# A change to a kernel

A Trainium2 kernel in raw Bass. Each change is traced through the code before it is run; then its result is given, and at the end why.

## The inputs

From the reference program:

~~~python
D_MODEL = 1024
BATCH = 1
SEQ = 512
DEPTH = 1
D_MIX = D_MODEL
D_REC = D_MIX // 2
D_ATT = D_MIX - D_REC
N_LRU_BLOCKS = 8
LRU_BLOCK = D_REC // N_LRU_BLOCKS
LRU_C = 8.0
CONV_WIDTH = 4
HEAD_DIM = 64
N_HEADS = D_ATT // HEAD_DIM
DILATED_PATTERNS = ((128, 1), (512, 4), (2048, 16))
ROPE_THETA = 10000.0
NORM_EPS = 1e-6
NEG_INF = -1e30
D_IN_PROJ = 2 * D_REC + 4 * D_ATT
SPLIT_IDX = (D_REC, 2 * D_REC, 2 * D_REC + D_ATT, 2 * D_REC + 2 * D_ATT, 2 * D_REC + 3 * D_ATT)
GRID_W = 64
CTX_LEN = 256
N_BRANCH = 3
BRANCH_WIDTH = D_MODEL // 2
POOL_WINDOWS = (2, 4, 8, 16)
POOL_GROUPS = len(POOL_WINDOWS)
POOL_GROUP_DIM = BRANCH_WIDTH // POOL_GROUPS
DIFF_HEAD_DIM = 64
DIFF_HEADS = BRANCH_WIDTH // (2 * DIFF_HEAD_DIM)
DIFF_V_DIM = 2 * DIFF_HEAD_DIM
DIFF_QK_WIDTH = DIFF_HEADS * 2 * DIFF_HEAD_DIM
DIFF_V_WIDTH = DIFF_HEADS * DIFF_V_DIM
ROPE_AXIS_FREQS = DIFF_HEAD_DIM // 4
Q_BLOCK = 128
RWKV_HEAD = 64
RWKV_HEADS = BRANCH_WIDTH // RWKV_HEAD
DECAY_LORA = 64
def setup_inputs(seed=0):
    out = dict(first_inputs(seed))
    for name, value in second_inputs(seed + 1).items():
        if name != "x":
            out[name + "_2"] = value
    return out
def setup_inputs(seed=0):
    import zlib
    import numpy as np
    out = dict(_drawn_inputs(seed))
    spreads = {}
    factors = {'conv_b': 3.531,
     'b_rg_a': 8.0,
     'b_rg_x': 8.0,
     'norm1_g_2': 4.24,
     'norm2_g_2': 3.234,
     'pool_scale_2': 3.405,
     'q_norm_g_2': 8.0,
     'k_norm_g_2': 8.0,
     'lambda_qk_2': 4.548,
     'subln_g_2': 27.596,
     'decay_w2_2': 6.55,
     'aaa_a0_2': 2.711,
     'aaa_a2_2': 3.628,
     'k_k_2': 22.417,
     'k_a_2': 3.399,
     'gn_w_2': 43.028,
     'gn_b_2': 64.0}
    for name, (base, spread) in spreads.items():
        noise = np.random.default_rng([zlib.crc32(name.encode()), seed]).standard_normal(out[name].shape)
        drawn = base * np.exp(spread * noise) if base else spread * noise
        out[name] = jnp.asarray(drawn.astype(out[name].dtype))
    for name, factor in factors.items():
        out[name] = (out[name] * factor).astype(out[name].dtype)
    return out
~~~

## The kernel

This version passes the check below. Parts that the changes do not touch are left out, as marked.

~~~python
import math
from contextlib import ExitStack
import numpy as np
import concourse.bass as bass
from concourse import mybir
F = mybir.dt.float32
I32 = mybir.dt.int32
U32 = mybir.dt.uint32
ALU = mybir.AluOpType
ACT = mybir.ActivationFunctionType
AX = mybir.AxisListType.X
D = 1024
S = 512
# ... lines 14 to 19 left out
EPS = 1e-6
# ... lines 21 to 35 left out
CONST_SPEC = [
    ("ident", 128), ("ones", 128), ("blk64", 128), ("perm1", 128), ("perm2", 128), ("tri", 128),
# ... lines 38 to 58 left out
class Count:
    def __init__(self, sem):
        self.sem, self.n, self.at = sem, 0, {}
    def up(self, *name):
        self.n += 16
        self.at[name] = self.n
        return self.sem, 16
    def __getitem__(self, name):
        return self.sem, self.at.get(name if isinstance(name, tuple) else (name,), 0)
class Line:
    def __init__(self, sem, chain):
        self.sem, self.chain, self.at = sem, chain, {}
# ... lines 71 to 73 left out
    def wait_ge(self, *tokens):
        for sem, value in tokens:
            if value > self.seen.get(id(sem), 0):
                self.seen[id(sem)] = value
                self.e.wait_ge(sem, value)
    def then_inc(self, *name):
        if not self.chain:
            self.ins.then_inc(self.sem, 1)
            self.n += 1
        assert self.dry or self.at[name] == self.n, name
        assert not self.dry or name not in self.at, name
        self.at[name] = self.n
        return self
    def mark(self, *name):
        self.at[name] = self.n
    def last(self):
        return self.sem, self.n
    def __getitem__(self, name):
        name = name if isinstance(name, tuple) else (name,)
        return self.sem, self.at.get(name, 0) if self.dry else self.at[name]
# ... lines 94 to 112 left out
    def tt(self, out, a, b, op):
        self.begins()
        return self.ends(self.e.tensor_tensor(out, a, b, op))
    def ts(self, out, a, s1, s2, op0, op1=None):
        self.begins()
        if s2 is None:
            return self.ends(self.e.tensor_scalar(out, a, s1, None, op0))
        return self.ends(self.e.tensor_scalar(out, a, s1, s2, op0, op1))
    def stt(self, out, a, s, b, op0, op1):
        self.begins()
        return self.ends(self.e.scalar_tensor_tensor(out=out, in0=a, scalar=s, in1=b, op0=op0, op1=op1))
# ... lines 124 to 126 left out
    def rec(self, out, a):
        self.begins()
        return self.ends(self.e.reciprocal(out, a))
# ... lines 130 to 132 left out
    def red(self, out, a, op, negate=None):
        self.begins()
        return self.ends(self.e.tensor_reduce(out, a, AX, op, negate=negate))
# ... lines 136 to 150 left out
    def act(self, out, a, func, **kw):
        self.begins()
        return self.ends(self.e.activation(out, a, func, **kw))
    def mm(self, out, lhs, rhs, start, stop):
        return self.ends(self.e.matmul(out, lhs, rhs, start=start, stop=stop))
    def tr(self, out, a, ident):
        return self.ends(self.e.transpose(out, a, ident))
# ... lines 158 to 163 left out
    def take(self, ring, *name):
        i = self.turn.get(ring, 0)
        self.turn[ring] = i + 1
        banks = ring[i % len(ring)]
        banks = banks if isinstance(banks, tuple) else (banks,)
        tokens = [t for b in banks if self.who[b] is not None for t in self.freed.get(self.who[b], ())]
        for b in banks:
            self.who[b] = name
        if len(banks) == 1:
            self.place[name] = self.tile[:, banks[0], :]
        else:
            self.place[name] = self.tile[:, banks[0]:banks[-1] + 1, :].rearrange("p a b -> p (a b)")
        return tokens
    def __getitem__(self, name):
        return self.place[name if isinstance(name, tuple) else (name,)]
    def free(self, token, *name):
        self.freed[name] = (token,)
# ... lines 181 to 195 left out
    def get(self, w, dt=None, **dims):
        a = self.t[:, self.top:self.top + w]
        self.top += w
        assert self.top <= self.n, (self.top, self.n)
        if dt is not None:
            a = a.bitcast(dt)
        if dims:
            names = " ".join(dims)
            a = a.rearrange(f"p ({names}) -> p {names}", **dims)
        return a
def bc(ap, n):
    return ap.unsqueeze(2).broadcast_to([128, ap.shape[1], n])
def bm(ap, n):
    return ap.unsqueeze(1).broadcast_to([128, n, ap.shape[1]])
ALL8 = (0, 1, 2, 3, 4, 5, 6, 7)
MBANK = (7,)
GBANK = (5,)
BRBANK = (0, 1, 3, 4, 5, 7)
LBANK = (0, 1, 2, 3, 4, 5, 6)
# ... lines 215 to 224 stand in the diff
        self.bufs, self.counts = bufs, counts
        self.slot = {c: n % len(bufs) for n, c in enumerate(order)}
        self.before = {c: order[n - len(bufs)] for n, c in enumerate(order) if n >= len(bufs)}
    def buf(self, c):
        return self.bufs[self.slot[c]]
    def count(self, c):
        return self.counts[self.slot[c]]
    def landed(self, c):
        return self.count(c)["w", c]
MAIN_CHUNKS = [0, 1, 2, 3, 6, 7, 8, 9, 10, 11, 4, 5, *range(14, 24), 12, 13, 24, 25, *range(26, 34), *range(40, 45)]
# ... lines 235 to 272 left out
def steps(text):
    for s in text.split():
        name, at = (s.split(".") + [""])[:2]
        yield (name, *map(int, at), *[0] * (3 - len(at)))
def build(nc, T_):
# ... lines 278 to 292 left out
    with ctx:
        A_ = ctx.enter_context(nc.sbuf_tensor("arena", [128, NCOL], F))
        PSUM = ctx.enter_context(nc.psum_tensor("psum", [128, 8, 512], F))
        def sem(n):
            return ctx.enter_context(nc.semaphore(n))
        T, V, A, G, Y = Line(sem("s_pe"), False), Line(sem("s_dve"), True), Line(sem("s_act"), True), \
            Line(sem("s_pool"), True), Line(sem("s_sp"), False)
        ps = Psum(PSUM)
# ... lines 301 to 304 left out
        d_par, d_cst, d_x, d_bias, d_lnc, d_pos, d_wbd, d_na = [
            dma(n) for n in ("par", "cst", "x", "bias", "lnc", "pos", "wbd", "na")]
        d_mod = [dma(f"mod{i}") for i in range(3)]
        d_g1, d_n1, d_n3, d_tb, d_xd, d_br, d_rw, d_gn = [
            dma(n) for n in ("g1", "n1", "n3", "tb", "xd", "br", "rw", "gn")]
# ... lines 310 to 319 left out
        ar = Arena(A_, NCOL - 4096)
# ... lines 321 to 324 left out
        C = {n: cst[:, a:b] for n, (a, b) in CONSTS.items()}
        P = {n: par[:, a:b] for n, (a, b) in COLS.items()}
        ident, ones = C["ident"], C["ones"]
        mark0 = ar.top
        X, HT = ar.get(4096, t=4, d=1024), ar.get(4096, k=8, s=512)
# ... lines 330 to 332 left out
        bias = ar.get(14 * 128)
# ... lines 334 to 356 left out
        ar.top = base + 2048
# ... lines 358 to 361 left out
        PW, lqb, SUB = ar.get(512, g=4, d=128), ar.get(256), ar.get(512)
        mark3 = ar.top
        PP = ar.get(4 * 528, m=4, s=528)
        pt = [ar.get(528) for _ in range(2)]
        B0 = ar.get(2048, m=4, s=512)
        QD, KD, VD = ar.get(2048, m=4, s=512), ar.get(3072, m=4, s=768), ar.get(3072, t=6, s=512)
        tmd = [ar.get(512) for _ in range(4)]
        B1, st2 = ar.get(2048, m=4, s=512), ar.get(64)
        Pm2 = [ar.get(768) for _ in range(2)]
# ... lines 371 to 377 stand in the diff
        YS = ar.get(2048, t=4, s=512)
        W2, A2, G2 = ar.get(512), ar.get(512), ar.get(512)
        mk_top = ar.top
        MK = ar.get(NMASK)
        IRK, COEF, STG, ka1 = ar.get(32, m=4, h=8), ar.get(32, t=4, h=8), ar.get(64), ar.get(4)
        MM = {n: MK[:, a:b] for n, (a, b) in MASKS.items()}
        mark4 = ar.top
        PR, vt, kt = [ar.get(772) for _ in range(2)], [ar.get(768) for _ in range(2)], [ar.get(768) for _ in range(2)]
        m01 = ar.get(16)
        ar.top = mark4
# ... lines 388 to 426 left out
        c4 = lambda n: slice(128 * n, 128 * n + 128)
# ... lines 428 to 431 left out
        ar.top = b01_top
# ... lines 433 to 436 left out
        ar.top = mark2 + 10240
# ... lines 438 to 460 left out
        ar.top = mark2 + 4096
        ht3 = [ar.get(1024) for _ in range(2)]
        tt_ = [ar.get(512) for _ in range(2)]
        ar.top = mark2 + 8192
# ... lines 465 to 467 left out
        ar.top = keep
# ... lines 469 to 478 left out
        ar.top = mark2 + 7168
# ... lines 480 to 505 left out
        def modulation_columns(j):
            T.wait_ge(A["mr", j], d_cst["cst"], *ps.take(ALL8, "mc", j))
            T.tr(ps["mc", j][:, 0:128], mrow[j % 3], ident)
            T.then_inc("mc", j)
        def turn8(name, n, h, ring):
            for half in range(2):
                T.wait_ge(*ps.take(ring, name, n, half))
                b = ps[name, n, half]
                for q in range(4):
                    T.tr(b[:, c4(q)], h[:, c4(4 * half + q)], ident)
                T.then_inc(name, n, half)
        def turn8_act(name, n, dst, i):
            A.wait_ge(T[name, n, 0])
            A.act(dst[:, 0:4, c4(i)], q4(ps[name, n, 0]), ACT.Copy).then_inc(name, n, 0)
# ... lines 520 to 542 left out
        def pre_scalar():
            def row(j):
# ... lines 545 to 547 left out
                A.act(mrow[j % 3], ps["mr", j][:, 0:128], ACT.Copy).then_inc("mr", j)
# ... lines 549 to 552 left out
            for i in range(4):
                A.act(sq1, X[:, i, :], ACT.Square, accum_out=small1[:, i:i + 1])
            A.wait_ge(V["eps"])
            A.act(small1[:, 12:16], small1[:, 0:4], ACT.Sqrt, bias=eps[:, 0:1], scale=1.0 / D).then_inc("sq1")
# ... lines 557 to 562 left out
            for j in (2, 3):
# ... lines 564 to 566 left out
                for k in (4 * j - 7, 4 * j - 5):
                    A.act(HT[:, k, :], HT[:, k, :], ACT.Identity, scale=mods[:, 8 + k:9 + k], bias=mods[:, k:k + 1])
                A.then_inc("ht", j)
        def pre_vector():
# ... lines 571 to 575 left out
            V.zero(eps[:, 0:1], value=EPS)
# ... lines 577 to 583 left out
            V.rec(small1[:, 24:28], small1[:, 12:16])
# ... lines 585 to 591 left out
            for j in (2, 3):
                columns(j)
                o = mods[:, 4 * j:4 * j + 4]
                V.stt(o, o, 1.0, P["npre"][:, 4 * j - 8:4 * j - 4], ALU.add, ALU.mult).then_inc("gmod", j)
# ... lines 596 to 630 left out
        def proj1_scalar():
            for t, (c, m) in enumerate(PROJ1):
                if t == 1:
# ... lines 634 to 637 left out
                    A.act(lw[2], lw[1], ACT.Exp).then_inc("lw2")
# ... lines 639 to 641 left out
                if c == 6:
                    A.act(XA[:, m, 4:516], b, ACT.Copy).then_inc("xa", m)
# ... lines 644 to 646 left out
                elif c == 10:
                    A.wait_ge(V["yan"])
                    A.act(VN[:, m, :], b, ACT.Copy).then_inc("v1", m)
# ... lines 650 to 653 left out
        def proj1_vector():
# ... lines 655 to 677 left out
            for c in (c1, c2, c3):
                V.stt(ang, rk, -c, ang, ALU.mult, ALU.add)
# ... lines 680 to 710 left out
        def ada_vector(j):
            V.wait_ge(T["w", ada_chunk(j)], d_bias["bias"])
# ... lines 713 to 716 left out
            V.tt(mrow[j % 3], ps["ada", j][:, 0:128], bias[:, c4(j - 4)], ALU.add).then_inc("ada", j)
# ... lines 718 to 728 left out
        def lru_gpsimd():
            G.dma(nbb, T_["norm_att"].partition_broadcast(128), d_na.up("na"))
            G.dma(bias, T_["bias"], d_bias.up("bias"))
# ... lines 732 to 751 left out
        def lru_scalar(t):
            m = t - 1
            if 0 <= m < 4:
                r_, i_, a_, s_ = lru_sets[m]
                for j, (bn, dst) in enumerate((("b_a", r_), ("b_x", i_))):
                    A.wait_ge(T["gate", m, j])
                    A.act(dst, ps["gate", m, j], ACT.Sigmoid, bias=P[bn][:, m:m + 1])
                    ps.free(A.last(), "gate", m, j)
                A.wait_ge(V["lw"])
                A.act(a_, r_, ACT.Exp, scale=lw[7][:, m:m + 1])
                A.act(s_, r_, ACT.Tanh, scale=lw[6][:, m:m + 1]).then_inc("th", m)
            m = t - 2
            if 0 <= m < 4:
                s_ = lru_sets[m][3]
                A.wait_ge(V["ms", m])
                A.act(s_, s_, ACT.Sqrt).then_inc("ms", m)
            if t == 8:
                A.wait_ge(V["ya", 3])
                for m in range(4):
                    A.act(squares[m], XC[:, m, :], ACT.Square).then_inc("rsq", m)
            if t == 10:
                A.wait_ge(T["rs"])
                A.act(norm, ps["rs"], ACT.Sqrt, bias=eps[:, 0:1], scale=1.0 / 512).then_inc("rsr")
                ps.free(A.last(), "rs")
        def lru_start_vector():
            V.wait_ge(A["lw2"])
            V.ts(lw[3], lw[2], 2.0, None, ALU.add)
            V.rec(lw[3], lw[3])
# ... lines 780 to 785 left out
            V.stt(lw[5], lw[5], 2.0, lw[2], ALU.mult, ALU.mult)
            V.stt(lw[5], lw[0], 0.0, lw[5], ALU.max, ALU.add)
            V.ts(lw[6], lw[5], 8.0, None, ALU.mult)
            V.ts(lw[7], lw[5], -8.0, None, ALU.mult).then_inc("lw")
        def lru_vector(t):
            cw = P["conv_w"]
            if t < 4:
# ... lines 793 to 795 left out
                for k in (1, 2, 3):
                    V.stt(xc, XA[:, t, 1 + k:513 + k], cw[:, 4 * k + t:4 * k + t + 1], xc, ALU.mult, ALU.add)
                V.then_inc("xc", t)
            m = t - 2
            if 0 <= m < 4:
# ... lines 801 to 803 left out
                V.rec(r_, r_)
                V.stt(s_, s_, 2.0, r_, ALU.mult, ALU.mult).then_inc("ms", m)
# ... lines 806 to 813 left out
            if t == 11:
                V.wait_ge(A["rsr"])
                V.rec(norm, norm)
                for m in range(4):
                    V.stt(XC[:, m, :], XC[:, m, :], P["norm_rec"][:, m:m + 1], norm, ALU.mult, ALU.mult)
                V.then_inc("yan")
        IT1 = [(i, h) for i in range(4) for h in range(8)]
        def att_tensor():
# ... lines 822 to 829 left out
            for x in range(len(IT1) + 3):
                if x + 1 < len(IT1):
                    scores(x + 1)
                if 0 <= x - 2 < len(IT1):
                    i, h = IT1[x - 2]
                    T.wait_ge(A["p1", x - 2], *ps.take(ABANK, "pt1", x - 2))
                    for j in range(i + 1):
                        T.tr(ps["pt1", x - 2][:, c4(j)], Pb[(x - 2) % 3][:, c4(j)], ident)
# ... lines 838 to 852 left out
        def att_gated_tensor(i):
            T.wait_ge(V["yb", i], *ps.take(ABANK if i < 3 else YTBANK, "yt", i))
            for q in range(4):
                T.tr(ps["yt", i][:, c4(q)], YB[i % 2][:, c4(q)], ident)
            T.then_inc("yt", i)
        def att_scalar():
            for x in range(len(IT1) + 3):
                if x < len(IT1):
# ... lines 861 to 866 left out
                    A.act(Pb[x % 3][:, 0:n], Sb[x % 3][:, 0:n], ACT.Exp, bias=st1[:, 56 + x % 3:57 + x % 3],
                          accum_out=st1[:, a:a + 1]).then_inc("p1", x)
                if 0 <= x - 2 < len(IT1):
# ... lines 870 to 873 left out
                    A.act(PTb[(x - 2) % 2][:, 0:n], ps["pt1", x - 2][:, 0:n], ACT.Copy).then_inc("pt1", x - 2)
                    ps.free(A.last(), "pt1", x - 2)
                if x in (11, 19, 27, 34):
                    i = (x - 11) // 8 if x < 34 else 3
                    A.wait_ge(V["yg", i])
                    A.act(sqj, YB[i % 2], ACT.Square, accum_out=st1[:, 40 + i:41 + i])
                if x in (12, 20, 28, 34):
                    i = (x - 12) // 8 if x < 34 else 3
                    A.act(st1[:, 44 + i:45 + i], st1[:, 40 + i:41 + i], ACT.Sqrt, bias=eps[:, 0:1],
                          scale=1.0 / 512).then_inc("yr", i)
# ... lines 884 to 887 left out
        def att_vector():
            V.wait_ge(d_lnc["lnc"], d_na["na"])
            for x in range(len(IT1) + 3):
                if x % 3 == 0 and x:
                    ada_vector(x // 3 + 3)
                if x < len(IT1):
# ... lines 894 to 898 left out
                    V.stt(s[:, 0:n], ps["s1", x][:, 0:n], 0.125, LNC[:, o:o + n], ALU.mult, ALU.add)
                    ps.free(V.last(), "s1", x)
                    V.red(st1[:, 56 + x % 3:57 + x % 3], s[:, 0:n], ALU.max, negate=True).then_inc("m1", x)
                if x % 8 == 0 and x > 15:
                    att_gated_vector((x - 16) // 8)
                if 0 <= x - 3 < len(IT1) and IT1[x - 3][1] == 7:
# ... lines 905 to 907 left out
                    V.rec(ri, st1[:, 8 + 8 * (i % 2):16 + 8 * (i % 2)])
# ... lines 909 to 911 left out
                    V.tt(y.rearrange("p (h d) -> p h d", h=8), b.rearrange("p (h d) -> p h d", h=8), bc(ri, 64), ALU.mult)
# ... lines 913 to 915 left out
                if x in (14, 22, 30, 34):
# ... lines 917 to 919 left out
                    V.rec(st1[:, 48 + i:49 + i], st1[:, 44 + i:45 + i])
                    V.stt(y, y, st1[:, 48 + i:49 + i], nbb, ALU.mult, ALU.mult).then_inc("yb", i)
# ... lines 922 to 969 left out
        def out1_scalar():
            def rms(x, n):
                A.act(sq2, x, ACT.Square, accum_out=nst[:, n:n + 1])
                A.act(nst[:, 16 + n:17 + n], nst[:, n:n + 1], ACT.Sqrt, bias=eps[:, 0:1], scale=1.0 / D).then_inc("nst", n)
            A.wait_ge(T["pv1", 31], V["yb", 3])
            for i in range(4):
# ... lines 976 to 980 left out
                A.act(msb[i % 2][:, 0:512], ps["mix", i, 0], ACT.Copy).then_inc("mix", i)
# ... lines 982 to 991 left out
        def out1_vector():
            def normed(x, n, g, b):
                h, k = ht2[NORMS.index(n) % 2], NORMS.index(n)
                V.wait_ge(A["nst", n])
                V.rec(nst[:, 32 + n:33 + n], nst[:, 16 + n:17 + n])
                if k > 1:
                    V.wait_ge(T["f2", NORMS[k - 2], 1])
                V.stt(h, x, nst[:, 32 + n:33 + n], g, ALU.mult, ALU.mult)
# ... lines 1000 to 1002 left out
            for i in range(4):
# ... lines 1004 to 1012 left out
                V.rec(nst[:, 40 + i:41 + i], nst[:, 24 + i:25 + i])
                V.stt(mx, mx, nst[:, 40 + i:41 + i], G1, ALU.mult, ALU.mult)
                V.tt(X[:, i, :], X[:, i, :], mx, ALU.add).then_inc("x1", i)
                if i == 0:
                    V.wait_ge(d_n1["n1"], d_n3["gs1"])
                    V.stt(gs1, gs1, 1.0, n1, ALU.add, ALU.mult)
                    V.stt(gsc, gsc, 1.0, n1, ALU.add, ALU.mult)
# ... lines 1020 to 1031 left out
        raw_of = {"q": lambda m: tmd[2 * (m % 2)], "k": lambda m: tmd[2 * (m % 2)], "kc": lambda m: KD[:, m, 0:256]}
        sq_of = {"q": lambda m: tmd[2 * (m % 2) + 1], "k": lambda m: tmd[2 * (m % 2) + 1],
                 "kc": lambda m: tmd[2 * (m % 2)][:, 0:256]}
# ... lines 1035 to 1038 left out
        def proj2_gpsimd():
# ... lines 1040 to 1042 left out
            G.dma(SUB, T_["subln"].partition_broadcast(128), d_tb.up("sub"))
# ... lines 1044 to 1046 left out
        def proj2_tensor():
# ... lines 1048 to 1051 left out
            def normed(n, m):
                yield
                w = wide(n)
                T.wait_ge(A["sq", n, m], *ps.take(ALL8, "bs", n, m))
# ... lines 1056 to 1080 left out
        def proj2_scalar():
            def normed(n, m):
# ... lines 1083 to 1088 left out
                A.act(sq_of[n](m), ps["p2", n, m][:, 0:w], ACT.Square).then_inc("sq", n, m)
                yield
                A.wait_ge(T["bs", n, m])
                A.act(sq_of[n](m), ps["bs", n, m][:, 0:w], ACT.Sqrt, bias=eps[:, 0:1], scale=1.0 / 64).then_inc("rt", n, m)
# ... lines 1093 to 1095 left out
            for n, m in TILES2:
                if n == "pool":
                    A.wait_ge(T["p2", n, m], V["pz"])
                    A.act(PP[:, m, 8:520], ps["p2", n, m], ACT.Copy).then_inc("pool", m)
                    ps.free(A.last(), "p2", n, m)
                    late.step()
                    if m == 3:
                        A.wait_ge(V["lq"])
                        A.act(small[:, 42:44], small[:, 40:42], ACT.Exp).then_inc("lq")
                elif n == "v":
                    A.wait_ge(T["p2", n, m])
                    A.act(VD[:, m, :], ps["p2", n, m], ACT.Copy).then_inc("v2", m)
# ... lines 1108 to 1113 left out
        def proj2_vector():
# ... lines 1115 to 1133 left out
            def normed(n, m):
                w, raw, sq = wide(n), raw_of[n](m), sq_of[n](m)
                yield
                V.wait_ge(A["rt", n, m])
                V.rec(sq, sq)
                V.stt(raw, ps["p2", n, m][:, 0:w], P["qn" if n == "q" else "kn"], sq, ALU.mult, ALU.mult).then_inc("nrm", n, m)
# ... lines 1140 to 1143 left out
                o = QD[:, m, :] if n == "q" else KD[:, m, 256:768]
                V.tt(o, raw, RP["cos2"], ALU.mult)
                V.wait_ge(T["rot2", n, m])
                V.tt(sq, ps["rot2", n, m], RP["sin2"], ALU.mult)
                ps.free(V.last(), "rot2", n, m)
                V.tt(o, o, sq, ALU.add).then_inc("qk", n, m)
# ... lines 1150 to 1152 left out
            for n, m in TILES2:
# ... lines 1154 to 1157 left out
                if (n, m) == ("pool", 3):
# ... lines 1159 to 1162 left out
                    V.red(small[:, 40:41], lqb[:, 0:64], ALU.add)
                    V.red(small[:, 41:42], lqb[:, 128:192], ALU.add).then_inc("lq")
                    V.wait_ge(A["lq"])
                    V.tt(lamc, small[:, 42:43], small[:, 43:44], ALU.subtract)
                    V.ts(lamc, lamc, 0.8 - 0.6 * math.exp(0.0), None, ALU.add)
            late.drain()
            V.mark("end2")
        IT2 = [(i, h) for i in range(4) for h in range(4)]
        NX = len(IT2)
        LAM1 = 1.0 - (0.8 - 0.6 * math.exp(0.0))
# ... lines 1173 to 1184 stand in the diff
                    T.wait_ge(W.landed(30), *ps.take(FBANK, "p3", fi))
                for k in ks:
                    T.mm(ps["p3", fi], wk(30)[:, k, c4(fi)], hl(k), k == 0, k == 7)
                if ks[-1] == 7:
                    T.then_inc("p3", fi)
            T.wait_ge(V["end2"], A["end2"])
# ... lines 1191 to 1216 stand in the diff
            out(3)
            T.mark("end3")
# ... lines 1219 to 1261 stand in the diff
                V.wait_ge(T["tb", i])
                V.cp(B1[:, :, c4(i)], q4(ps["tb", i])).then_inc("b1", i)
                ps.free(V.last(), "tb", i)
            for x in range(NX + 5):
                if x < NX:
                    o = 4 * (x % 2)
                    for mp in range(2):
# ... lines 1269 to 1275 stand in the diff
                    V.wait_ge(A["e2", x - 1, 1])
                    V.rec(rc, st2[:, 8 + o:9 + o])
                    V.stt(rc, sum0(*IT2[x - 1]), lamc, rc, ALU.mult, ALU.mult)
# ... lines 1279 to 1298 stand in the diff
        has_c = lambda fi: fi not in (0, 1, 2, 3, 14)
        end3 = lambda: (T["end3"], V["end3"], A["end3"], d_br["b1"], d_xd["x"])
        GJ = [(n, m) for n in range(3) for m in range(8)]
        def gate_load(i):
            n, m, h_ = i // 16, i // 2 % 8, i % 2
            if i > 2:
                Y.wait_ge(T["gw", i - 3])
            src = T_["w"][34 + 2 * n + m // 4, :, 1024 * (m % 4) + 512 * h_:1024 * (m % 4) + 512 * h_ + 512]
            Y.dma(GP3[i % 3].rearrange("p k n -> p (k n)"), src, d_gw[i % 3].up(i))
# ... lines 1308 to 1318 left out
        def proj3_tensor():
            def values(fi):
                for hf in range(2):
                    T.wait_ge(V["sh", fi], *ps.take(ALL8, "vt", fi, hf))
                    for q in range(4 - 2 * hf):
                        T.tr(ps["vt", fi, hf][:, c4(q)], vt[fi % 2][:, c4(4 * hf + q)], ident)
# ... lines 1325 to 1327 left out
            def keys(m):
# ... lines 1329 to 1334 left out
            for c, m, fi in TILES3:
# ... lines 1336 to 1350 left out
                if 4 <= fi < 8:
                    late.pend.append(keys(fi - 4))
# ... lines 1353 to 1356 left out
        def proj3_scalar():
            def values(fi):
                for hf in range(2):
                    n = 4 - 2 * hf
                    A.wait_ge(T["vt", fi, hf])
                    A.act(VR[:, 4 * hf:4 * hf + n, c4(fi - 8)], ps["vt", fi, hf][:, 0:n * 128].rearrange("p (q s) -> p q s", q=n),
                          ACT.Copy)
# ... lines 1364 to 1366 left out
            def keys(m):
                A.wait_ge(V["kk0", m])
                A.act(kt[m % 2], KK[:, m, :], ACT.Square).then_inc("kq", m)
                yield
                for hf, (o, n) in enumerate(((0, 512), (512, 256))):
                    A.wait_ge(T["kb", m, hf])
                    A.act(kt[m % 2][:, o:o + n], ps["kb", m, hf][:, 0:n], ACT.Sqrt, bias=eps[:, 2:3])
# ... lines 1374 to 1377 left out
            for c, m, fi in TILES3:
                if fi > 1:
                    A.wait_ge(V["sh", fi - 2])
                if has_c(fi):
                    A.wait_ge(T["p3c", fi])
                    A.act(PR[fi % 2][:, 1:257], ps["p3c", fi][:, 0:256], ACT.Copy)
# ... lines 1384 to 1386 left out
                A.act(PR[fi % 2][:, 258:770], ps["p3", fi], ACT.Copy).then_inc("p3", fi)
                ps.free(A.last(), "p3", fi)
                if 4 <= fi < 8:
                    g = keys(fi - 4)
# ... lines 1391 to 1399 left out
        def proj3_vector():
            def keys(m):
# ... lines 1402 to 1406 left out
                V.rec(q_, q_)
                V.tt(kc, kc, q_, ALU.mult)
            V.wait_ge(*end3())
            V.tt(IRK, C["ind"].rearrange("p (m h) -> p m h", m=4), bc(P["r_k"], 8), ALU.mult)
# ... lines 1411 to 1417 left out
            for c, m, fi in TILES3:
# ... lines 1419 to 1433 left out
                for dst, o, n in ((dl, 258, 512), (dc, 1, 256)):
                    if dst is not None:
                        V.ts(dst, pr[:, o:o + n], m01[:, fi:fi + 1], None, ALU.mult)
                        V.stt(dst, pr[:, o - 1:o - 1 + n], P["mu0"][:, fi:fi + 1], dst, ALU.mult, ALU.add)
                        V.stt(dst, pr[:, o + 1:o + 1 + n], P["mu1"][:, fi:fi + 1], dst, ALU.mult, ALU.add)
                V.then_inc("sh", fi)
                g = keys(fi - 4)
# ... lines 1441 to 1460 left out
        def gate_scalar(j):
# ... lines 1462 to 1465 left out
            A.act(GO, ps["gt", n, m], ACT.Copy).then_inc("gt", n, m)
# ... lines 1467 to 1469 left out
        rows = lambda i: slice(64 * i, 64 * i + 64)
        h8 = lambda a: a.rearrange("p (h n) -> p h n", h=8)
        cut = lambda i: slice(32 * i, 32 * i + 32)
# ... lines 1473 to 1486 left out
        def finish_tensor(c, ring, n):
# ... lines 1488 to 1495 left out
            for q in range(4):
                T.tr(ps["ft", c][:, c4(q)], YS[:, i, c4(q)], ident)
            T.then_inc("ft", c)
            yield
        def finish_scalar(c, st, n):
# ... lines 1501 to 1503 left out
            A.act(st[:, 16:24], st[:, 8:16], ACT.Sqrt, bias=eps[:, 1:2], scale=1.0 / 64).then_inc("fr", c)
# ... lines 1505 to 1507 left out
            A.act(B2[:, :, c4(c - 2)], q4(ps["ft", c]), ACT.Copy).then_inc("b2", c)
            ps.free(A.last(), "ft", c)
            yield
        def finish_vector(d, n, c, q_, st, y_done):
            i = c - 2
            y = YS[:, i, :]
            y3, y4, q3 = [a.rearrange("p (h d) -> p h d", h=n_) for a, n_ in ((y, 8), (y, 4), (q_, 8))]
            V.wait_ge(T["wa", 0, 5, 1], T["wa", 1, 5, 1])
            V.red(st[:, 0:8], y3, ALU.add)
            V.ts(st[:, 0:8], st[:, 0:8], 1.0 / 64, None, ALU.mult)
            V.tt(y3, y3, bc(st[:, 0:8], 64), ALU.subtract)
# ... lines 1519 to 1521 left out
            V.red(st[:, 8:16], q3, ALU.add).then_inc("fv", c)
            yield
            V.wait_ge(A["fr", c])
            V.rec(st[:, 24:32], st[:, 16:24])
            V.tt(y3, y3, bc(st[:, 24:32], 64), ALU.mult)
            V.wait_ge(d_gn["gn_b_2"])
            V.tt(y4, y4, GW, ALU.mult)
            yield
            V.tt(y4, y4, GBi, ALU.add)
            V.tt(q3, VR[:, c, :].rearrange("p (h d) -> p h d", h=8), bc(COEF[:, i, :], 64), ALU.mult)
# ... lines 1532 to 1538 left out
        def rec_tensor(step, d, n, h_, fin):
# ... lines 1540 to 1562 left out
            elif step in ("kn0", "kn1"):
                j = int(step[2])
                T.wait_ge(V["kb%d" % j, d, n], *ps.take(ring, "kn", d, n, j))
                for m in range(4):
                    T.tr(ps["kn", d, n, j][:, c4(m)], B.KB[:, j, m, :], ident)
# ... lines 1568 to 1611 left out
            elif step == "a":
                p, b = B.halves[h_], ps["x0", d, n, h_]
                T.wait_ge(T["gv", d, n, h_], V["mp", d, 2 * n + h_])
# ... lines 1615 to 1638 left out
            elif step == "y":
                if lat(d, n):
                    T.wait_ge(*ps.take(B.ybank, "y", d, n))
                    b, kept = ps["y", d, n], [B.MP[(2 * n + B.halves[p]) % 4] for p in range(2)]
                    for m in range(4):
# ... lines 1644 to 1646 left out
                        for q in range(2):
                            h, hs = 2 * m + q, slice(128 * m + 64 * q, 128 * m + 64 * q + 64)
# ... lines 1649 to 1666 left out
        def rec_scalar(step, d, n, h_, fin):
            B, c = recs[d], recs[d].order[n]
            if step in ("w", "p1"):
# ... lines 1670 to 1675 left out
                for m in range(4):
                    A.act(dst[:, m, :], ps["wa", d, n, k][:, c4(m)], ACT.Sigmoid, bias=P[b0][:, 4 * d + m:4 * d + m + 1])
                A.then_inc("wa", d, n, k)
                ps.free(A.last(), "wa", d, n, k)
            elif step == "p2":
                A.wait_ge(V["ls", d, n])
                for m in range(4):
                    A.act(B.e2[:, m, :], B.ag[:, m, :], ACT.Identity, scale=P["k_a"][:, m:m + 1], bias=ka1[:, m:m + 1])
                A.then_inc("e2a", d, n)
                if n:
                    A.wait_ge(V["ar", d, n - 1], V["kb0", d, n - 1])
                    if n > 2:
                        A.wait_ge(V["mp", d, 2 * n - 4])
                L8, own_ = B.L.rearrange("p m (c t) -> p (m c) t", c=2), B.Lr[:, :, 1 - d:65 - d]
                A.act(own_, L8, ACT.Exp, scale=-KAPPA)
                A.act(B.ex, B.L, ACT.Exp, scale=KAPPA)
                A.act(B.DD[n % 3].rearrange("p m c -> p (m c)").unsqueeze(2), B.Lr[:, :, 64 * (1 - d):64 * (1 - d) + 1],
                      ACT.Copy).then_inc("e", d, n)
            elif step == "kn":
                for j in range(2):
# ... lines 1696 to 1700 left out
                    A.act(B.KNB[n % 2][:, j, :], ps["kn", d, n, j], ACT.Copy).then_inc("kn", d, n, j)
                    ps.free(A.last(), "kn", d, n, j)
            elif step in ("a", "s"):
# ... lines 1704 to 1712 left out
                for q in range(2):
                    A.act(out[rows(p), q], m4(ps["x0", d, n, h_][rows(p ^ q), 0:256]), ACT.Copy)
                A.then_inc(nm, d, n, h_)
            elif step == "y":
                if lat(d, n) and not second(n):
                    A.wait_ge(T["y", d, n])
                    A.act(YS[:, c - 2, :], ps["y", d, n], ACT.Copy).then_inc("y", c)
# ... lines 1720 to 1751 left out
        def rec_vector(step, d, n, h_, fin):
# ... lines 1753 to 1755 left out
            if step == "ls":
                L, sig, back = flat(B.L), flat(B.sig), slice(None, None, (1, -1)[d])
# ... lines 1758 to 1761 left out
            elif step == "p2":
# ... lines 1763 to 1765 left out
                V.stt(B.ag, B.ag, -1.0, B.part(2, n, c), ALU.mult, ALU.mult)
# ... lines 1767 to 1840 left out
            elif step == "a":
                if (n, h_) == (0, 0):
                    V.wait_ge(G["z", d])
                    V.zero(B.MP[0]).then_inc("mp", d, 0)
            elif step == "m":
# ... lines 1846 to 1849 left out
                if i < 12:
                    V.tt(B.MP[i % 4], m4(ps["x0", d, n, h_][:, 256:512]), B.MP[(i - 1) % 4], ALU.add)
                    ps.free(V.last(), "x0", d, n, h_)
                    V.tt(B.MP[i % 4], B.MP[i % 4], bc(B.DD[n % 3][:, :, B.halves[h_]], 64), ALU.mult).then_inc("mp", d, i)
# ... lines 1854 to 1924 left out
        def merge_vector(last):
            V.wait_ge(*rend(0), *rend(1))
            for j, (n, m) in enumerate(GJ):
                if (n, m) == (2, 0):
# ... lines 1929 to 1937 left out
                    V.stt(GC, GC, 1.0, P["n2c"], ALU.add, ALU.mult)
                    V.cp(SHB, bc(SHC, 128))
                    V.tt(WG, WRT, bc(GC, 36), ALU.mult).then_inc("wg")
# ... lines 1941 to 1956 left out
        def route_tensor():
# ... lines 1958 to 1962 left out
            def out(i, hf, part):
                if part == 0:
                    T.wait_ge(W.landed(43 + hf), *ps.take(SIX, "ow", i, hf))
                for k in range(4 * part, 4 * part + 4):
                    T.mm(ps["ow", i, hf], MG[:, k, c4(i)], wk(43 + hf)[:, k, :], k == 0, k == 7)
                if part:
                    T.then_inc("ow", i, hf)
                    if i == 3:
                        T.mark("w", 43 + hf)
            def turned(i, half):
                T.wait_ge(V["x2", i, half], *ps.take(SIX, "f4", i, half))
                for q in range(4):
                    T.tr(ps["f4", i, half][:, c4(q)], X[:, i, c4(4 * half + q)], ident)
# ... lines 1976 to 2046 left out
        def route_scalar():
            ss = small
            def turned(i, half):
                A.wait_ge(T["f4", i, half])
                A.act(HT[:, 4 * half:4 * half + 4, c4(i)], q4(ps["f4", i, half]), ACT.Copy).then_inc("f4", i, half)
                ps.free(A.last(), "f4", i, half)
            def square(i, hf):
# ... lines 2054 to 2056 left out
                A.act(ht3[i % 2][:, 512 * hf:512 * hf + 512], X[:, i, 512 * hf:512 * hf + 512], ACT.Square, scale=1.0 / 32,
                      accum_out=ss[:, 4 * hf + i:4 * hf + i + 1])
            def rows(i):
                A.wait_ge(V["sb", i])
                for j in range(2):
                    A.act(at_row(i, j), C["place128"], ACT.Identity, scale=Q12[:, i, j:j + 1], bias=P12[:, i, j:j + 1])
                A.then_inc("ar", i)
            A.wait_ge(T["br36"])
            A.act(BR, ps["br36"][:, 0:36], ACT.Copy).then_inc("br36")
            ps.free(A.last(), "br36")
            for i in range(4):
# ... lines 2068 to 2072 left out
                A.then_inc("sq", i)
                turned(i, 1)
                A.wait_ge(V["sm", i])
                A.act(ss[:, 12 + i:13 + i], ss[:, 8 + i:9 + i], ACT.Sqrt).then_inc("ss", i)
                A.wait_ge(V["rs", i])
                A.act(ht3[i % 2], X[:, i, :], ACT.Copy, scale=ss[:, 16 + i:17 + i]).then_inc("h3", i)
            rows(3)
        def gating_scalar():
            A.wait_ge(V["gex"])
            A.act(gex, gex, ACT.Exp).then_inc("gex")
            A.wait_ge(V["dif"])
            A.act(exd, dif, ACT.Exp).then_inc("exd")
# ... lines 2085 to 2093 left out
        def route_vector():
            ss = small
            def out(i, hf):
                xs = X[:, i, hf * 512:(hf + 1) * 512]
                V.wait_ge(T["ow", i, hf])
                V.tt(tt_[hf], ps["ow", i, hf], rowA[:, hf * 512:(hf + 1) * 512], ALU.mult)
                ps.free(V.last(), "ow", i, hf)
                V.wait_ge(d_xb["x"])
                V.tt(xs, xs, tt_[hf], ALU.add).then_inc("x2", i, hf)
            def norm(i):
                V.wait_ge(A["sq", i])
                V.stt(ss[:, 8 + i:9 + i], ss[:, i:i + 1], EPS, ss[:, 4 + i:5 + i], ALU.add, ALU.add).then_inc("sm", i)
                V.wait_ge(A["ss", i])
                V.rec(ss[:, 16 + i:17 + i], ss[:, 12 + i:13 + i]).then_inc("rs", i)
            def group(i):
                V.wait_ge(T["rt", i], A["br36"])
                V.stt(GP[:, i, 0:4], ps["rt", i][:, 0:4], ss[:, 16 + i:17 + i], BR[:, 0:4], ALU.mult, ALU.add)
                V.stt(LG, ps["rt", i][:, 4:36], ss[:, 16 + i:17 + i], BR[:, 4:36], ALU.mult, ALU.add)
# ... lines 2112 to 2117 left out
            def expert(i):
# ... lines 2119 to 2127 left out
                V.stt(COL[:, i, :], H64[:, i, :], -NP / 2.0, EF[:, i, :], ALU.mult, ALU.add)
# ... lines 2129 to 2131 left out
            def place(i):
# ... lines 2133 to 2135 left out
                V.red(R12[:, i, :].unsqueeze(2), prod, ALU.add)
# ... lines 2137 to 2140 left out
                V.stt(P0[:, i, :], at_row(i, 1), M0[:, i, 1:2], P0[:, i, :], ALU.mult, ALU.add).then_inc("p0", i)
# ... lines 2142 to 2159 left out
        def gating_vector():
            V.ts(pg.unsqueeze(2), GM[:, :, 0:1], -1.0, None, ALU.mult)
            V.tt(gex, GP[:, :, 0:4], bc(pg, 4), ALU.add).then_inc("gex")
# ... lines 2163 to 2326 left out
        def experts_tensor(T, V, A, ps, W_, xg, n, over_slots=lambda p: None):
# ... lines 2328 to 2345 left out
        def experts_vector(T, V, A, ps, n, first, yo, over_slots=iter(()), gating=lambda: None):
# ... lines 2347 to 2381 left out
        def experts_scalar(T, V, A, ps, n, gating=lambda: None):
# ... lines 2383 to 2390 left out
            def back(p):
# ... lines 2392 to 2394 left out
                A.act(ACT_T, q4(ps["eb", p]), ACT.Copy).then_inc("act", p)
# ... lines 2396 to 2613 left out
def chunks(i):
# ... lines 2615 to 2621 left out
    at = 0
# ... lines 2623 to 2659 left out
def constants():
# ... lines 2661 to 2667 left out
    s2 = (p // 32) * 32 + (p % 32 + 16) % 32
# ... lines 2669 to 2693 left out
        before = (t < s) if d == 0 else (t > s)
# ... lines 2695 to 2747 left out
~~~

## The check

Each version is built for the chip and then run in the instruction-level simulator with its race detector on. The run must end, and the outputs must be finite and agree with the reference within bounds. A version can fail by a data race, a semaphore race, a deadlock, NaN or inf, wrong values, a read of memory that it has not written, or a refusal by the build. The simulator fills memory that was never written with NaN and refuses most reads of bytes that still belong to an earlier tile. The race detector takes semaphore waits and drains, with what follows from them, as order. Queue order serves between TensorE's matmuls and transposes, except in the row-tile case below; on another engine it does not order a compute instruction's write after an earlier compute instruction's read, whatever the distance. It also counts as data races, when nothing orders them, two engines on one PSUM bank and 32-partition quadrant, reads included; two matmuls from different row tiles of one tiling mode into one bank and quadrant; and two Pool instructions in which different Q7 cores both read or both write the same 16 partitions, the cores being counted from each operand's start partition. A wait on an engine's compute instruction covers its earlier compute instructions. Most reads of SBUF or PSUM bytes last written under another tensor's name are refused, padding included.

## Change 1, to the kernel above

~~~diff
--- before.py
+++ after.py
@@ -215,10 +215,10 @@
 ABANK = (1, 2, 3, 4, 0)
 OBANK = (5, 6)
 YTBANK = (2,)
-SPAIR = ((0, 1), (2, 3))
-TPAIR = ((4, 5),)
-YBANK = (6,)
-XBANK = (7,)
+STRIO = ((0, 1, 2), (3, 4, 5))
+TBANK = (6,)
+YBANK = (7,)
+XBANK = (2, 3, 4, 5)
 FBANK = (0, 1)
 class Stream:
     def __init__(self, bufs, counts, order):
@@ -371,7 +371,8 @@
         over = Arena(A_, mark3 + 4 * 528 + 2 * 528 + 2048, mark3)
         Pm = [[over.get(768) for _ in range(2)] for _ in range(2)] + [Pm2]
         AT = [over.get(768) for _ in range(2)]
-        ATN = [tmd[0], tmd[1]]
+        ATN = [tmd[0], tmd[1], tmd[3], ar.get(512)]
+        st4 = ar.get(64)
         ar.top = mark2
         R, K, VR = ar.get(2048, m=4, s=512), ar.get(3072, m=4, s=768), ar.get(3072, t=6, s=512)
         WL, AL, SG, KK = ar.get(768), ar.get(768), ar.get(512), ar.get(3072, m=4, s=768)
@@ -1173,12 +1174,12 @@
         def diff_gpsimd():
             G.wait_ge(V["b1", 3])
             G.dma(brd[1], B1.rearrange("p m s -> p (m s)"), d_br.up("b1"))
-        sum0 = lambda i, h: st2[:, 44 + 4 * (i % 2) + h:45 + 4 * (i % 2) + h]
+        sum0 = lambda i, h: st4[:, 16 + 4 * i + h:17 + 4 * i + h]
         def diff_tensor():
             def out(i):
                 T.wait_ge(V["yd", i], *ps.take(XBANK, "tb", i))
                 for q in range(4):
-                    T.tr(ps["tb", i][:, c4(q)], ATN[i % 2][:, c4(q)], ident)
+                    T.tr(ps["tb", i][:, c4(q)], ATN[i][:, c4(q)], ident)
                 T.then_inc("tb", i)
             def entry(fi, ks):
                 if ks[0] == 0:
@@ -1191,26 +1192,36 @@
             for x in range(NX + 3):
                 if x < NX:
                     i, h = IT2[x]
-                    for mp in range(2):
-                        T.wait_ge(*ps.take(SPAIR, "s2", x, mp))
-                        b, r = ps["s2", x, mp], slice(64 * mp, 64 * mp + 64)
-                        T.mm(b[:, 0:512], QD[r, h, c4(i)], KD[r, h, 0:512], True, True)
-                        T.mm(b[:, 512:768], QD[r, h, c4(i)], KD[r, h, 512:768], True, True).then_inc("s2", x, mp)
+                    T.wait_ge(*ps.take(STRIO, "s2", x))
+                    for mp, at, keys in ((0, 0, slice(0, 512)), (1, 768, slice(0, 256)), (1, 1024, slice(256, 768)), (0, 512, slice(512, 768))):
+                        r = slice(64 * mp, 64 * mp + 64)
+                        if at == 512:
+                            T.wait_ge(T["low", x])
+                        T.mm(ps["s2", x][:, at:at + keys.stop - keys.start], QD[r, h, c4(i)], KD[r, h, keys], True, True)
+                        if at == 768:
+                            T.then_inc("low", x)
+                        if keys.stop == 768:
+                            T.then_inc("s2", x, mp)
                 if 0 <= x - 2 < NX:
-                    T.wait_ge(V["mix2", x - 2], *ps.take(TPAIR, "pt2", x - 2))
-                    for j in range(6):
-                        T.tr(ps["pt2", x - 2][:, c4(j)], Pm[(x - 2) % 3][0][:, c4(j)], ident)
-                    T.then_inc("pt2", x - 2)
+                    T.wait_ge(V["mix2", x - 2], *ps.take(TBANK, "ptl", x - 2))
+                    for j in range(3):
+                        T.tr(ps["ptl", x - 2][:, c4(j)], Pm[(x - 2) % 3][0][:, c4(j)], ident)
+                    T.then_inc("ptl", x - 2)
                 if 0 <= x - 3 < NX:
                     i, h = IT2[x - 3]
                     if h == 0:
                         T.wait_ge(*ps.take(YBANK, "o2", i))
-                    T.wait_ge(A["pt2", x - 3])
+                    T.wait_ge(A["pth", x - 3])
                     for j in range(6):
                         T.mm(ps["o2", i][:, c4(h)], AT[(x - 3) % 2][:, c4(j)], VD[:, j, c4(h)], j == 0, j == 5)
                     T.then_inc("pv2", x - 3)
-                if x % 4 == 1 and x >= 9:
-                    out((x - 9) // 4)
+                if 0 <= x - 2 < NX:
+                    T.wait_ge(*ps.take(TBANK, "pth", x - 2))
+                    for j in range(3, 6):
+                        T.tr(ps["pth", x - 2][:, c4(j - 3)], Pm[(x - 2) % 3][0][:, c4(j)], ident)
+                    T.then_inc("pth", x - 2)
+                if x >= NX:
+                    out(x - NX)
                 if x > NX:
                     entry(0, range(0, 4) if x == NX + 1 else range(4, 8))
             entry(1, range(8))
@@ -1219,43 +1230,39 @@
         def diff_scalar():
             A.wait_ge(T["end2"], V["end2"], d_br["b0"])
             for x in range(NX + 4):
+                if 0 <= x - 2 < NX:
+                    A.wait_ge(T["ptl", x - 2])
+                    if x > 3:
+                        A.wait_ge(T["pv2", x - 4])
+                    A.act(AT[(x - 2) % 2][:, 0:384], ps["ptl", x - 2][:, 0:384], ACT.Copy)
+                    ps.free(A.last(), "ptl", x - 2)
                 if x < NX:
                     o, i = 4 * (x % 2), IT2[x][0]
                     for mp in range(2):
                         total = (sum0(*IT2[x]), st2[:, 8 + o:9 + o])[mp]
                         A.wait_ge(V["m2", x, mp])
                         if x > 2:
-                            A.wait_ge(T["pt2", x - 3])
-                        if IT2[x][1] == 0 and i > 1:
-                            A.wait_ge(V["yv", i - 2])
-                        A.act(Pm[x % 3][mp], ps["s2", x, mp][:, 0:768], ACT.Exp, bias=st2[:, o + mp:o + mp + 1],
+                            A.wait_ge(T["pth", x - 3])
+                        A.act(Pm[x % 3][mp], ps["s2", x][:, 768 * mp:768 * mp + 768], ACT.Exp, bias=st2[:, o + mp:o + mp + 1],
                               accum_out=total).then_inc("e2", x, mp)
-                        ps.free(A.last(), "s2", x, mp)
+                    ps.free(A.last(), "s2", x)
                 if 0 <= x - 2 < NX:
-                    A.wait_ge(T["pt2", x - 2])
-                    if x > 3:
-                        A.wait_ge(T["pv2", x - 4])
-                    A.act(AT[(x - 2) % 2], ps["pt2", x - 2][:, 0:768], ACT.Copy).then_inc("pt2", x - 2)
-                    ps.free(A.last(), "pt2", x - 2)
+                    A.wait_ge(T["pth", x - 2])
+                    A.act(AT[(x - 2) % 2][:, 384:768], ps["pth", x - 2][:, 0:384], ACT.Copy).then_inc("pth", x - 2)
+                    ps.free(A.last(), "pth", x - 2)
                 if 0 <= x - 3 < NX and IT2[x - 3][1] == 3:
                     i = IT2[x - 3][0]
-                    y, sq = ATN[i % 2], tmd[2]
+                    y, sq = ATN[i], tmd[2]
                     A.wait_ge(T["pv2", x - 3])
-                    if i > 0:
-                        A.wait_ge(V["yv", i - 1])
-                    if i > 1:
-                        A.wait_ge(T["tb", i - 2])
                     A.act(y, ps["o2", i], ACT.Copy)
                     ps.free(A.last(), "o2", i)
                     for q in range(4):
-                        A.act(sq[:, c4(q)], y[:, c4(q)], ACT.Square, accum_out=st2[:, 32 + q:33 + q])
+                        A.act(sq[:, c4(q)], y[:, c4(q)], ACT.Square, accum_out=st4[:, 4 * i + q:4 * i + q + 1])
                     A.mark("y2", i)
-                if 0 <= x - 4 < NX and IT2[x - 4][1] == 3:
+                if x - 4 in (7, 15):
                     i = IT2[x - 4][0]
                     A.wait_ge(V["yv", i])
-                    if i > 0:
-                        A.wait_ge(V["yd", i - 1])
-                    A.act(st2[:, 36:40], st2[:, 52:56], ACT.Sqrt, scale=1.0 / 128).then_inc("yd", i)
+                    A.act(st4[:, 44 + 4 * i:52 + 4 * i], st4[:, 28 + 4 * i:36 + 4 * i], ACT.Sqrt, scale=1.0 / 128).then_inc("yd", i)
             A.mark("end3")
         def diff_vector():
             def out(i):
@@ -1269,7 +1276,7 @@
                         V.wait_ge(T["s2", x, mp])
                         if x > 1:
                             V.wait_ge(A["e2", x - 2, mp])
-                        V.red(st2[:, o + mp:o + mp + 1], ps["s2", x, mp][:, 0:768], ALU.max, negate=True).then_inc("m2", x, mp)
+                        V.red(st2[:, o + mp:o + mp + 1], ps["s2", x][:, 768 * mp:768 * mp + 768], ALU.max, negate=True).then_inc("m2", x, mp)
                 if 0 <= x - 1 < NX:
                     o, p = 4 * ((x - 1) % 2), Pm[(x - 1) % 3]
                     rc = st2[:, 16 + o:17 + o]
@@ -1279,20 +1286,22 @@
                     V.stt(p[0], p[1], rc, p[0], ALU.mult, ALU.subtract).then_inc("mix2", x - 1)
                 if 0 <= x - 4 < NX and IT2[x - 4][1] == 3:
                     i = IT2[x - 4][0]
-                    s4 = st2[:, 44 + 4 * (i % 2):48 + 4 * (i % 2)]
+                    s4 = st4[:, 16 + 4 * i:20 + 4 * i]
                     V.wait_ge(A["y2", i])
                     V.tt(s4, s4, s4, ALU.mult)
-                    V.stt(st2[:, 52:56], s4, 128.0 * EPS, st2[:, 32:36], ALU.mult, ALU.add).then_inc("yv", i)
-                if 0 <= x - 5 < NX and IT2[x - 5][1] == 3:
+                    V.stt(st4[:, 32 + 4 * i:36 + 4 * i], s4, 128.0 * EPS, st4[:, 4 * i:4 * i + 4], ALU.mult, ALU.add).then_inc("yv", i)
+                if x - 5 in (7, 15):
                     i = IT2[x - 5][0]
-                    y = ATN[i % 2]
-                    y4 = y.rearrange("p (h d) -> p h d", h=4)
+                    r8 = st4[:, 44 + 4 * i:52 + 4 * i]
                     V.wait_ge(A["yd", i])
-                    V.rec(st2[:, 40:44], st2[:, 36:40])
-                    V.tt(y4, y4, bc(st2[:, 40:44], 128), ALU.mult)
-                    V.stt(y, y, -LAM1, SUB, ALU.mult, ALU.mult).then_inc("yd", i)
-                if x % 4 == 2 and x >= 10:
-                    out((x - 10) // 4)
+                    V.rec(r8, r8)
+                    for n in (i - 1, i):
+                        y = ATN[n]
+                        y4 = y.rearrange("p (h d) -> p h d", h=4)
+                        V.tt(y4, y4, bc(st4[:, 48 + 4 * n:52 + 4 * n], 128), ALU.mult)
+                        V.stt(y, y, -LAM1, SUB, ALU.mult, ALU.mult).then_inc("yd", n)
+                if NX < x < NX + 4:
+                    out(x - NX - 1)
             out(3)
             V.mark("end3")
         TILES3 = [(30 + fi // 4, fi % 4, fi) for fi in range(15)]
~~~

### Trace

1. The diff, in order.
 - Rings: STRIO = banks (0,1,2)/(3,4,5), TBANK 6, YBANK 7, XBANK 2..5. FBANK stays 0,1.
 - Arena: ATN grows to four tiles (`tmd[3]` and a new 512), and `st4` of 64 columns is new.
 - `sum0` moves to `st4[16+4i+h]`, and `out` transposes `ATN[i]`.
 - Scores: one take per x, four matmuls, a "low" token, and two "s2" tokens.
 - Probability transposes: split into "ptl" and "pth", three columns of tiles each, both on bank 6.
 - T `out` moves to x = 16, 17, 18.
 - Scalar: two AT half copies, Exp reading `768*mp`, one free of "s2", the "yv"/"tb"/"yd" waits dropped, Sqrt of eight at x = 11 and 19.
 - Vector: red reads `768*mp`, "yv" goes to `st4`, "yd" comes in pairs at x = 12 and 20, and `out` moves to x = 17, 18, 19.

2. Score layout. A trio flattens to 1536 floats. mp 0 covers 0..767, which is bank 0 and columns 0..255 of bank 1. mp 1 covers 768..1535, which is columns 256..511 of bank 1 and all of bank 2. The four outputs start at 0 (512 wide), 768 (256), 1024 (512) and 512 (256), so each stays within one bank. Before the change every mp had its own pair of banks.

3. Do the two row tiles collide on bank 1? The matmul at 768 uses rows 64..127 and the one at 512 uses rows 0..63. The first carries `T.then_inc("low", x)`, and `if at == 512: T.wait_ge(T["low", x])` precedes the second. The Trainium skill's PSUM page says that start clears written-bits over the bank but leaves data, so the 768..1023 values survive; neither group accumulates. This closes with the "low" wait.

4. The "s2" tokens. `keys.stop == 768` holds at 1024 (mp 1) and then at 512 (mp 0). V waits `T["s2", x, 0]` first, which is the later one and covers all four matmuls. Reading 0:768 is therefore safe against TensorE.

5. Can ScalarE and VectorE meet on bank 1? At x = 0, V issues red(0,0) on columns 0..767 and marks "m2",0,0. It then issues red(0,1) on 768..1535, whose waits are `T["s2", 0, 1]`, already met, and none on A because x > 1 is false. A waits `V["m2", 0, 0]` and issues Exp(0,0) on `[:, 0:768]`, banks 0 and 1. `V["m2", 0, 0]` covers red(0,0) and earlier work but not red(0,1). No wait in V names `A["e2", 0, 0]` before red(0,1). Both instructions span all 128 partitions.

6. Could a later x be ordered through another engine? At x = 8, red(8,1) waits only `A["e2", 6, 1]`. A, before Exp(8,0), waits `T["ptl", 6]`, `T["pv2", 4]`, `V["m2", 8, 0]` and `T["pth", 5]`. "ptl",6 rests on `V["mix2", 6]`, which V issues at iteration 7, ahead of red(8,1). Nothing orders red(8,1) with Exp(8,0). At x = 15 the pattern is the same, on banks 3, 4, 5, sharing bank 4. The PSUM page of the Trainium skill says ScalarE read with VectorE read on one bank and quadrant raises a collision even at disjoint columns. The check counts this as a data race. The finding stands from the first trip onward.

7. Bank 6 and the AT halves. At T iteration 5, "ptl",3 takes bank 6 after A frees "pth",2. pv2 of 2 waits `A["pth", 2]`. "pth",3 takes bank 6 after A frees "ptl",3. A's low copy of 3 waits `T["pv2", 1]`, the last reader of AT[1]. The high half follows that wait. A's Exp waits `T["pth", x-3]`, which follows "ptl" on TensorE, so Pm[x%3] is free. This closes.

8. `st4` indices. Squares occupy 0..15, sums 16..31, "yv" 32..47. Sqrt at i = 1 reads 32..39 and writes 48..55. At i = 3 it reads 40..47 and writes 56..63. r8 matches, and `48+4n` gives 48, 52, 56, 60. All 64 columns are in range and each is written by accum_out, stt or Sqrt before use. The dropped "yv"/"yd" waits guarded shared columns that are now separate per i, and ATN[i] is no longer reused, so the dropped "tb" wait is not needed. The V stt of i = 1 is covered by `A.wait_ge(V["yv", i])`, which covers i = 0 as well.

9. Space. The growth is 576 columns (2304 bytes) before `ar.top = mark2`. The arena total cannot be formed from the printed lines.

10. End of the loop: does `out` follow "yd"? V writes "yd",0 and 1 at x = 12. It writes "yd",2 and 3 at x - 5 = 15, so x = 20. V's `if NX < x < NX + 4` gives out(0) at 17, out(1) at 18 and out(2) at 19. out(2) begins with `V.wait_ge(T["tb", 2])`. T issues "tb",2 at x = 18 after `T.wait_ge(V["yd", i], ...)` with i = 2. V reaches "yd",2 only at x = 20, behind out(2) in its own queue. T and V therefore wait on each other.

11. Does anything release that cycle? A at x = 19 waits `V["yv", 3]`, which V issues in iteration 19 ahead of out(2), so A posts "yd" and ends. No increment of T's or V's semaphore comes from elsewhere. The old code issued "yd",2 at x = 16 and out(2) at 18. The hang is certain if the run gets that far.

12. Weighing. Two faults hold on every schedule. The unordered V and A reads of bank 1 are met at x = 0, the first score tile. The T/V cycle on "yd",2 and "tb",2 is met only at the close of the attention loop. With the race detector active during the run, the bank-sharing reads should be reported first. The deadlock remains the alternative if races are reported only at the end. The forecast is a data race on PSUM bank 1 between the Exp of mp 0 and the max of mp 1.

Verdict before the run: it fails with a data race (chance of passing: 2 in 100).

### Result

The version failed with a data race.

~~~text
PsumBankConflict: PSUM bank conflict (core 0): Activation READ(psum) and the earlier DVE READ(psum) both use PSUM bank 1, partitions 0-31, and nothing orders them: the earlier instruction is DVE instruction #380 and engine Activation is only synchronized with DVE instructions through #379.
Prior Instruction I-11193 : DVE TensorReduce wait:S[s_dve]>=379 out=[dt.float32@arena_set+45877:[[57024, 128], [1, 1]]] in=[dt.float32@psum_set+768:[[4096, 128], [1, 768]]] op=AluOpType.max axis=AxisListType.X negate=True  update:S[s_dve]++1
Current Instruction I-14629 : ACT Activation wait:S[s_act]>=199 out=[dt.float32@arena_set+28372:[[57024, 128], [1, 768]], dt.float32@arena_set+48004:[[57024, 128], [1, 1]]] in=[dt.float32@psum_set:[[4096, 128], [1, 768]], dt.float32@arena_set+45876:[[57024, 128], [1, 1]], 1, 0] func=ActivationFunctionType.Exp  update:S[s_act]++1
~~~

## Trying a fix

Step 5 found it: DVE #380 is red(0,1), reading from psum+768; the Activation is Exp(0,0), whose `V["m2", 0, 0]` synchronizes only through #379. Exp needs both maxima finished. Step 10's cycle on "yd",2 and "tb",2 also needs out(2) behind "yd",2.

~~~diff
--- before.py
+++ after.py
@@ -1241,5 +1241,5 @@
                     for mp in range(2):
                         total = (sum0(*IT2[x]), st2[:, 8 + o:9 + o])[mp]
-                        A.wait_ge(V["m2", x, mp])
+                        A.wait_ge(V["m2", x, 1])
                         if x > 2:
                             A.wait_ge(T["pth", x - 3])
@@ -1301,6 +1301,6 @@
                         V.tt(y4, y4, bc(st4[:, 48 + 4 * n:52 + 4 * n], 128), ALU.mult)
                         V.stt(y, y, -LAM1, SUB, ALU.mult, ALU.mult).then_inc("yd", n)
-                if NX < x < NX + 4:
-                    out(x - NX - 1)
+                if x > NX + 1:
+                    out(x - NX - 2)
             out(3)
             V.mark("end3")
~~~

Both maxima now precede either Exp of one x, and the next scores in that trio wait for the Exps. V's out(0), out(1) and out(2) move to x = 18, 19 and 20, the last after "yd",2, with out(3) after the loop. T issues pv2 of 15 before waiting for "yd",2. The message puts st4's end at 48052, below 52928. A left-out load overlapping the new 576 columns remains the risk. Chance of passing: 87 in 100.

The patched version passed the check.

The pass confirms that the patched lines satisfy the check, though the patched version was not run on a chip. The wait cures the bank race, and map 0's Exp gives up its overlap with map 1's maximum. Moving VectorE's `out(2)` behind "yd",2 breaks the cycle; `out(0)` and `out(1)` come one trip later than that needs. No run tested either hunk alone. The worry about left-out loads did not come true.

## Why change 1 failed

The deciding rule is in the check and in the Trainium skill's PSUM page: two engines on one bank and quadrant collide, even both reading and at disjoint columns. Before the change each map had its own pair of banks in SPAIR, so the same wait was enough. That page measured error 1004 and mostly wrong data for colliding readers, so overlap harms a chip too. This kernel on a chip is not run.

The trace in hindsight. The forecast was right, and step 5 decided it at x = 0.

Step 6 is false in "red(8,1) waits only `A["e2", 6, 1]`": the code also has `V.wait_ge(T["s2", x, mp])`. That token precedes Exp(8,0) and orders nothing against it, so the conclusion stands.

The second fault, in steps 10 and 11, recounts correctly, but the failing run stopped earlier, so the hang was not run.

Step 12's doubt about late race reports was a guess, settled by the run. Step 9 left the space total open for want of printed lines.

To carry over. When a change packs two results into PSUM banks that they share, list every access per bank and 32-partition quadrant, reads included, and check that waits order any two by different engines, directly or through others, even at disjoint columns. When work is batched to a later trip, check that no engine waits, ahead of it in its own queue, for something that depends on it.
